# A change to a kernel

A Trainium2 kernel in Tile. Each change is traced through the code before it is run; then its result is given, and at the end why.

## The inputs

From the reference program:

~~~python
D_MODEL = 1024
BATCH = 1
SEQ = 128
DEPTH = 2
DEC_BATCH = 1
DEC_SEQ = 512
PAST_LEN = 128
GRID_W = 64
EPS = 1e-6
MLA_HEADS = 8
MLA_NOPE = 64
MLA_ROPE = 32
MLA_QK = MLA_NOPE + MLA_ROPE
MLA_V = 64
MLA_Q_RANK = 384
MLA_KV_RANK = 256
MLA_WIDTH = MLA_HEADS * MLA_V
ROPE_THETA = 10000.0
ATTN_BLOCK = 128
GDN_HEADS = 4
GDN_DK = 128
GDN_DV = 128
GDN_KW = GDN_HEADS * GDN_DK
GDN_VW = GDN_HEADS * GDN_DV
GDN_CHUNK = 64
CONV_W = 5
CM_GROUPS = 4
CM_CHUNK = 128
CM_WIDTH = 512
CM_GW = CM_WIDTH // CM_GROUPS
N_BRANCH = 3
BRANCH_W = 512
SPLIT_SIZES = (MLA_Q_RANK, MLA_KV_RANK, MLA_ROPE, MLA_WIDTH,
               2 * GDN_KW + GDN_VW, 2 * GDN_HEADS, 2 * GDN_HEADS, GDN_VW,
               CM_WIDTH, CM_WIDTH, CM_WIDTH, N_BRANCH * D_MODEL)
D_IN = sum(SPLIT_SIZES)
kernel_name = "hybrid_mla_gdn_chunkmlp_prefix_diffusion_step"
~~~

The reference program's inputs, by name, type and shape:

~~~text
x_prompt: float32 [1, 128, 1024]
x_sample: float32 [1, 512, 1024]
cache_ckv: float32 [1, 2, 128, 256]
cache_krope: float32 [1, 2, 128, 32]
state_gdn: float32 [1, 2, 2, 4, 128, 128]
c: float32 [1, 1024]
c_ctx: float32 [1024]
norm_g: float32 [2, 1024]
w_mod: float32 [2, 1024, 3072]
b_mod: float32 [2, 3072]
w_in: float32 [2, 1024, 7856]
q_a_norm: float32 [2, 384]
w_uq: float32 [2, 384, 768]
kv_a_norm: float32 [2, 256]
w_ukv: float32 [2, 256, 1024]
q_norm: float32 [2, 96]
k_norm: float32 [2, 96]
conv_w: float32 [2, 5, 1536]
a_log: float32 [2, 2, 4]
dt_bias: float32 [2, 2, 4]
gdn_onorm: float32 [2, 128]
cm_ln_g: float32 [2, 512]
cm_ln_b: float32 [2, 512]
w_s: float32 [2, 4, 128, 128]
b_s: float32 [2, 4, 128]
w_branch: float32 [2, 3, 512, 1024]
w_o: float32 [2, 1024, 1024]
~~~

## The kernel

This version passes the check below. Parts that the changes do not touch are left out, as marked.

~~~python
from contextlib import ExitStack
import concourse.bass as bass
import concourse.tile as tile
from concourse import mybir
from concourse._compat import with_exitstack
F32 = mybir.dt.float32
F32R = mybir.dt.float32r
I32 = mybir.dt.int32
AF = mybir.ActivationFunctionType
ALU = mybir.AluOpType
AX = mybir.AxisListType
PSUM = bass.MemoryType.PSUM
P = 128
NT = 640
NL = 512
HF = 320
KM = 8
DEPTH = 2
NB = {"G": 13, "V": 3, "qkv": 6, "C": 5, "D": 8, "ld": 1, "th": 4, "iv": 7, "Q": 8, "R": 12, "raw": 3, "hi": 3, "lo": 3}
EPS = 1e-6
HP = 100000
QK_SCALE = 96.0 ** -0.5
GELU_C = 0.7978845608028654
GELU_A = 0.044715
B_CQ, B_CKV, B_ZA, B_QKV, B_ZB, B_CU, B_CV, B_ZC, B_GL = 0, 3, 5, 9, 21, 25, 29, 33, 37
BLOCK_COLS = (
# ... lines 27 to 39 left out
def trunk_kernel(ctx: ExitStack, tc: tile.TileContext, a, o, depth=DEPTH, dump=None):
    nc = tc.nc
    V, S, G, PE = nc.vector, nc.scalar, nc.gpsimd, nc.tensor
    const = ctx.enter_context(tc.tile_pool(name="const", bufs=1))
    lay = ctx.enter_context(tc.tile_pool(name="lay", bufs=2))
    sb = ctx.enter_context(tc.tile_pool(name="sb", bufs=2))
    ps = ctx.enter_context(tc.tile_pool(name="ps", bufs=2, space=PSUM))
    uid = [0]
    def T(shape, tag, dt=F32, bufs=None, pool=None):
        uid[0] += 1
        kw = {} if bufs is None else {"bufs": bufs}
        return (pool or sb).tile(shape, dt, tag=tag, name=f"{tag}_{uid[0]}", **kw)
    def pdense():
        return T([P, 512], "dn", pool=ps, bufs=2)
    def pnorm():
        return T([P, 512], "p2", pool=ps, bufs=2)
    def p1():
        return T([P, 512], "mm", pool=ps, bufs=2)
    def p2():
        return T([P, 1024], "p2", pool=ps, bufs=2)
    def X(tag, shape, dt=F32):
        return T(shape, tag, dt, bufs=NB[tag])
    def rsqrt(v, y, w):
        V.tensor_scalar(w.bitcast(I32), v.bitcast(I32), 1, None, ALU.logical_shift_right)
        V.tensor_scalar(y.bitcast(I32), w.bitcast(I32), -1.0, float(0x5F3759DF), ALU.mult, ALU.add)
        for _ in range(3):
            V.tensor_tensor(w, v, y, ALU.mult)
            V.scalar_tensor_tensor(w, w, -0.5, y, ALU.mult, ALU.mult)
            V.scalar_tensor_tensor(y, w, 1.5, y, ALU.add, ALU.mult)
        return y
    def R(shape):
        return X("R", shape)
    def dbg(name, t):
        if dump and name in dump:
            nc.sync.dma_start(dump[name], t)
    def cload(name, shape):
        t = T(shape, "c_" + name, pool=const)
        nc.sync.dma_start(t, a[name])
        return t
    cc = cload("cc", [P, KM, 2])
    sel = cload("sel", [P, 2])
    ident = cload("ident", [P, P])
    dram = ctx.enter_context(tc.tile_pool(name="dram", bufs=1, space=bass.MemoryType.DRAM))
    xt = [None] * KM
    xsrc = [a["xT"][:, k, :] for k in range(KM)]
    masks = T([P, 5, P], "c_masks", pool=const)
    LE, GE, GT, LT, ONE = range(5)
    m01 = T([P, 2], "c_m01", pool=const)
    i16 = T([P, 16], "c_i16", pool=const)
    msk16 = T([P, 2, 32], "c_msk16", pool=const)
    cos = T([P, 6, 32], "c_cos", pool=const)
    sin = T([P, 6, 32], "c_sin", pool=const)
    s32 = T([P, KM, 32], "c_s32", pool=const)
    V.memset(s32, 0.0)
    cth = T([P, KM, 2], "c_cth", pool=const)
    S.activation(cth, cc, AF.Tanh, scale=0.5)
    V.scalar_tensor_tensor(cth, cth, 1.0, cc, ALU.add, ALU.mult)
    V.tensor_scalar(s32[:, :, 0:2], cth, 0.5, None, ALU.mult)
    def wload(src):
        w = X("raw", [P, 512])
        nc.sync.dma_start(w[:, 0 : src.shape[1]], src)
        return w
    def split_w(w, hi, lo):
        S.copy(hi, w)
        V.tensor_tensor(lo, w, hi, ALU.subtract)
    def wsplit(src, m=P):
        n = src.shape[1]
        w, hi, lo = wload(src), X("hi", [P, 512], F32R), X("lo", [P, 512], F32R)
        with tc.high_priority(HP):
            split_w(w[:, 0:n], hi[:, 0:n], lo[:, 0:n])
        return [(hi[:, c : c + m], lo[:, c : c + m]) for c in range(0, n, m)]
    def mm3(out, ah, al, bh, bl, start, stop):
        PE.matmul(out, ah, bh, start=start, stop=False)
        PE.matmul(out, ah, bl, start=False, stop=False)
        PE.matmul(out, al, bh, start=False, stop=stop)
    def dense(wk, xh, xl, evac, m=P):
        for hf in range(2):
            acc = pdense()
            cs = slice(hf * HF, hf * HF + HF)
            for k, (wh, wl) in enumerate(wk):
                mm3(acc[0:m, 0:HF], wh, wl, xh[k][:, cs], xl[k][:, cs], k == 0, k == len(wk) - 1)
            with tc.high_priority(HP):
                evac(acc[0:m, 0:HF], hf * HF, hf * HF + HF)
    class Mod:
        def __init__(self, l):
            self.l = l
            self.bm = T([P, 24], "bmod", pool=lay)
            nc.sync.dma_start(self.bm, a["b_mod"][l])
            self.ng = T([P, KM], "normg", pool=lay)
            nc.sync.dma_start(self.ng, a["norm_g"][l])
            self.raw = T([P, 24, 2], "mod", pool=lay)
            self.sc = T([P, KM, 2], "scale", pool=lay)
            self.gate = T([P, KM, 2], "gate", pool=lay)
        def block(self, j, tag="raw"):
            acc = pdense()
            for hf in range(2):
                w = X(tag, [P, 4, P])
                nc.sync.dma_start(w, a["w_mod"][self.l, j, hf])
                for q in range(4):
                    PE.matmul(acc[32 * q : 32 * q + 32, 0:P], s32[:, 4 * hf + q, :], w[:, q, :], start=(hf == 0), stop=(hf == 1), tile_position=(0, 32 * q))
            rows = X("Q", [P, P])
            S.copy(rows, acc[:, 0:P])
            pm = pdense()
            PE.matmul(pm[:, 0:2], rows, sel, start=True, stop=True)
            m = self.raw[:, j, :]
            S.activation(m, pm[:, 0:2], AF.Identity, bias=self.bm[:, j : j + 1])
            k = j % 8
            if j // 8 == 1:
                V.tensor_scalar(self.sc[:, k, :], m, 1.0, self.ng[:, k : k + 1], ALU.add, ALU.mult)
            if j // 8 == 2:
                V.tensor_scalar(self.gate[:, k, :], m, 0.25, None, ALU.mult)
    STREAMS = ((0, NL, 0), (NL, NT, 1))
    def norm_add(pn, k):
        sq = X("C", [P, NT])
        S.activation(sq, xt[k], AF.Square)
        for t in range(5):
            PE.matmul(pn[:, 8 * t : 8 * t + 1], sq[:, t * P : (t + 1) * P], masks[:, ONE, 0:1], start=(k == 0 and t == 0), stop=(k == KM - 1), skip_group_check=True)
    def make_h(pn, md):
        var, rstd = R([P, 5]), R([P, 5])
        V.tensor_scalar(var, pn[:, 0:40].rearrange("p (a b) -> p a b", b=8)[:, :, 0], 1.0 / 1024, EPS, ALU.mult, ALU.add)
        rsqrt(var, rstd, R([P, 5]))
        prs = p2()
        for t in range(5):
            PE.matmul(prs[:, t * P : (t + 1) * P], rstd[:, t : t + 1].broadcast_to([P, P]), ident, start=True, stop=True)
        hh, hl = [], []
        for k in range(KM):
            n = X("qkv", [P, NT])
            hi = T([P, NT], f"hh{k}", F32R, bufs=1)
            lo = T([P, NT], f"hl{k}", F32R, bufs=1)
            for c0, c1, s in STREAMS:
                V.scalar_tensor_tensor(n[:, c0:c1], xt[k][:, c0:c1], md.sc[:, k, s : s + 1], prs[:, c0:c1], ALU.mult, ALU.mult)
                S.activation(hi[:, c0:c1], n[:, c0:c1], AF.Identity, bias=md.raw[:, k, s : s + 1])
                V.scalar_tensor_tensor(lo[:, c0:c1], n[:, c0:c1], md.raw[:, k, s : s + 1], hi[:, c0:c1], ALU.add, ALU.subtract)
            hh.append(hi)
            hl.append(lo)
        return hh, hl
    def tanh2(psrc, tag="th"):
        t = X("th", [P, HF])
        S.activation(t, psrc, AF.Tanh, scale=0.5)
        return t
    def split2(f):
        hi = X("D", [P, NT], F32R)
        S.copy(hi, f)
        lo = X("D", [P, NT], F32R)
        V.tensor_tensor(lo, f, hi, ALU.subtract)
        return hi, lo
    def spill(t):
        uid[0] += 1
        d_ = dram.tile([P, NT], F32, tag=f"sp{uid[0]}", name=f"sp{uid[0]}")
        nc.sync.dma_start(d_, t)
        return d_
    def layer(l, md, hh, hl, fill):
        K = Kern()
        def lvec(name, shape, src=None):
            t = T(shape, "l_" + name, pool=lay)
            nc.sync.dma_start(t, a[name][l] if src is None else src)
            return t
        def win(b, evac):
            dense(wsplit(a["w_in"][l, b, 0]) + wsplit(a["w_in"][l, b, 1]), hh, hl, evac)
        smallT = X("C", [48, NT])
        dense(wsplit(a["w_small"][l], 48), hh, hl, lambda acc, c0, c1: V.tensor_copy(smallT[:, c0:c1], acc), m=48)
        pt = p1()
        for t in range(5):
            PE.transpose(pt[:, 48 * t : 48 * t + 48], smallT[:, t * P : (t + 1) * P], ident[0:48, 0:48])
        tok = T([P, 5, 48], "tok", bufs=1)
        V.tensor_copy(tok, pt[:, 0:240].rearrange("p (a b) -> p a b", b=48))
        nc.sync.dma_start(o["new_krope"][l], tok[:, 4, 0:32])
        alog = lvec("a_log", [P, 8], a["a_log"][l].partition_broadcast(P))
        dtb = lvec("dt_bias", [P, 8], a["dt_bias"][l].partition_broadcast(P))
        nea = T([P, 8], "nea", bufs=1)
        S.activation(nea, alog, AF.Exp)
        V.tensor_scalar(nea, nea, -1.0, None, ALU.mult)
        bc58 = lambda v: v.unsqueeze(1).broadcast_to([P, 5, 8])
        xa = T([P, 5, 8], "g_xa", bufs=1)
        V.tensor_tensor(xa, tok[:, :, 32:40], bc58(dtb), ALU.add)
        ya = T([P, 5, 8], "g_ya", bufs=1)
        S.activation(ya, xa, AF.Abs)
        S.activation(ya, ya, AF.Exp, scale=-1.0)
        za = T([P, 5, 8], "g_za", bufs=1)
        V.tensor_scalar(za, ya, 2.0, None, ALU.add)
        V.reciprocal(za, za)
        V.tensor_tensor(za, za, ya, ALU.mult)
        z2 = T([P, 5, 8], "g_z2", bufs=1)
        V.tensor_tensor(z2, za, za, ALU.mult)
        acc = T([P, 5, 8], "g_acc", bufs=1)
        V.tensor_scalar(acc, z2, 2.0 / 17, 2.0 / 15, ALU.mult, ALU.add)
        for n in (13, 11, 9, 7, 5, 3, 1):
            V.tensor_tensor(acc, acc, z2, ALU.mult)
            V.tensor_scalar(acc, acc, 2.0 / n, None, ALU.add)
        V.tensor_tensor(acc, acc, za, ALU.mult)
        V.tensor_scalar(xa, xa, 0.0, None, ALU.max)
        V.tensor_tensor(acc, acc, xa, ALU.add)
        g = T([P, 5, 8], "g_g", bufs=1)
        V.tensor_tensor(g, acc, bc58(nea), ALU.mult)
        beta = T([P, 5, 8], "g_beta", bufs=1)
        S.activation(beta, tok[:, :, 40:48], AF.Exp, scale=-1.0)
        V.tensor_scalar(beta, beta, 1.0, None, ALU.add)
        V.reciprocal(beta, beta)
        gflat = g.rearrange("p a b -> p (a b)")
        pg = p1()
        for j, m in enumerate((LE, GE, GT, LT, ONE)):
            PE.matmul(pg[:, 40 * j : 40 * j + 40], masks[:, m, :], gflat, start=True, stop=True)
        E = T([P, 5, 5, 8], "g_E", bufs=1)
        S.activation(E.rearrange("p a b c -> p (a b c)"), pg[:, 0:200], AF.Exp)
        nE = T([P, 2, 5, 8], "g_nE", bufs=1)
        V.tensor_scalar(nE, E[:, 0:2], -1.0, None, ALU.mult)
        dbg(f"E{l}", E)
        dbg(f"beta{l}", beta)
        convw = lvec("conv_w", [P, 12, 5])
        onorm = lvec("gdn_onorm", [P, 1])
        def conv_block(j, outs):
            buf = X("C", [P, NT + 8])
            G.memset(buf[:, 0:2], 0.0)
            G.memset(buf[:, 514:518], 0.0)
            G.memset(buf[:, 646:648], 0.0)
            def evac(acc, c0, c1):
                if c0 == 0:
                    S.copy(buf[:, 2:322], acc)
                else:
                    S.copy(buf[:, 322:514], acc[:, 0:192])
                    S.copy(buf[:, 518:646], acc[:, 192:320])
            win(B_QKV + j, evac)
            cv = X("C", [P, 644])
            S.activation(cv, buf[:, 0:644], AF.Copy, scale=convw[:, j, 0:1])
            for w in range(1, 5):
                V.scalar_tensor_tensor(cv, buf[:, w : w + 644], convw[:, j, w : w + 1], cv, ALU.mult, ALU.add)
            th = X("C", [P, 644])
            S.activation(th, cv, AF.Tanh, scale=0.5)
            V.scalar_tensor_tensor(outs[0], th[:, 0:512], 1.0, cv[:, 0:512], ALU.add, ALU.mult)
            V.scalar_tensor_tensor(outs[1], th[:, 516:644], 1.0, cv[:, 516:644], ALU.add, ALU.mult)
        brB = []
        def qkv_head(h):
            out = []
            for j in (h, 4 + h, 8 + h):
                t = X("qkv", [P, 5, P])
                conv_block(j, (t[:, 0:4, :], t[:, 4, :]))
                out.append(t)
            return out
        def gdn_head(h, qT, kT, vT):
            gx = [X("G", [P, 5, P]), X("G", [P, 5, P])]
            for d in range(2):
                for t in range(5):
# ... lines 282 to 317 left out
            at = [X("G", [P, 5, P]), X("G", [P, 5, P])]
            v5 = lambda p_: p_[:, 0:640].rearrange("p (a b) -> p a b", b=P)
            pgq, pgk = p2(), p2()
            for t in range(5):
# ... lines 322 to 329 left out
            Y = inverse(Bc, br2)
# ... lines 331 to 343 left out
            def vnew(d, t, rp):
                pvn = p1()
                PE.matmul(pvn[:, 0:P], Y[d][:, t, :], rp, start=True, stop=True)
                S.activation(vn[d][:, t, :], pvn[:, 0:P], AF.Copy, scale=br2[:, d, t : t + 1])
                if t != (3, 0)[d]:
                    vs = T([P, P], "Q", bufs=NB["Q"])
                    V.tensor_scalar(vs, pvn[:, 0:P], res[:, d, t : t + 1], None, ALU.mult)
                    return vs
            def att_out(t, acc_z):
                po = p1()
                PE.matmul(po[:, 0:P], at[0][:, t, :], vn[0][:, t, :], start=True, stop=False)
                PE.matmul(po[:, 0:P], at[1][:, t, :], vn[1][:, t, :], start=False, stop=True)
                if acc_z:
                    V.tensor_tensor(z[:, t, :], po[:, 0:P], z[:, t, :], ALU.add)
                else:
                    V.tensor_copy(z[:, t, :], po[:, 0:P])
            for d in range(2):
# ... lines 361 to 367 left out
            for step in range(4):
                for d in range(2):
                    t = step if d == 0 else 3 - step
                    col = 4 * d + h
                    pks = p1()
# ... lines 373 to 376 left out
                    if zdone[t] == 0:
                        S.activation(z[:, t, :], pks[:, P : 2 * P], AF.Copy, scale=E[:, d, t, col : col + 1])
                    else:
                        V.scalar_tensor_tensor(z[:, t, :], pks[:, P : 2 * P], E[:, d, t, col : col + 1], z[:, t, :], ALU.mult, ALU.add)
                    vs = vnew(d, t, rp)
# ... lines 382 to 412 left out
        def inverse(B, br2):
            u4 = lambda t_: t_.rearrange("p (d a) b -> p d a b", d=2)
            Br = X("iv", [P, 5, 32])
            for q in range(4):
# ... lines 417 to 423 left out
            MIR = [16 * (j // 16) + 15 - j % 16 for j in range(32)]
# ... lines 425 to 463 left out
            Y = [X("G", [P, 5, P]), X("G", [P, 5, P])]
            for d in range(2):
                G.memset(Y[d], 0.0)
            YT = X("iv", [P, 5, 64])
            G.memset(YT, 0.0)
            for q in range(4):
                qs = slice(32 * q, 32 * q + 32)
                S.copy(Y[0][qs, :, qs], Y2[qs, 0:5])
                V.tensor_copy(Y[1][qs, :, qs], Y2[qs, 5:10])
                d = 0 if q < 2 else 1
                c = 32 * (q % 2)
                (S.copy if q % 2 else V.tensor_copy)(YT[qs, :, c : c + 32], Y2T[qs, 5 * d : 5 * d + 5, :])
            pc = p2()
            for t in range(5):
# ... lines 478 to 494 left out
            for t in range(5):
                cs = slice(32 * t, 32 * t + 32)
                PE.matmul(pe[32:64, cs], Y2[32:64, t, :], t2[32:64, t, :], start=True, stop=True, tile_position=(32, 32))
                PE.matmul(pe[64:96, cs], Y2[64:96, 5 + t, :], t2[64:96, t, :], start=True, stop=True, tile_position=(64, 64))
            v3 = lambda p_, sl: p_[sl, 0:160].rearrange("p (a b) -> p a b", b=32)
            for b in range(2):
                s0, s1 = slice(64 * b, 64 * b + 32), slice(64 * b + 32, 64 * b + 64)
# ... lines 502 to 515 left out
                cs = slice(64 * t, 64 * t + 64)
                PE.matmul(pg_[lo_, cs], t3[up_, t, :], Y[0][up_, t, up_], start=True, stop=True, tile_position=(64, 0))
                PE.matmul(pg_[up_, cs], t3[lo_, t, :], Y[1][lo_, t, lo_], start=True, stop=True, tile_position=(0, 64))
            V.tensor_scalar(Y[0][lo_, :, up_], pg_[lo_, 0:320].rearrange("p (a b) -> p a b", b=64), -1.0, None, ALU.mult)
            V.tensor_scalar(Y[1][up_, :, lo_], pg_[up_, 0:320].rearrange("p (a b) -> p a b", b=64), -1.0, None, ALU.mult)
            return Y
        def silu_block(b, tag):
            zt = X(tag, [P, NT])
            def evac(acc, c0, c1):
                th = tanh2(acc)
                V.scalar_tensor_tensor(zt[:, c0:c1], th, 1.0, acc, ALU.add, ALU.mult)
            win(b, evac)
            return zt
        def gelu_block(b, tag):
            gt_ = T([P, NT], tag, bufs=1)
            def evac(acc, c0, c1):
                q_ = X("th", [P, HF])
                S.activation(q_, acc, AF.Square)
                V.scalar_tensor_tensor(q_, q_, 1.0 / GELU_A, acc, ALU.add, ALU.mult)
                S.activation(q_, q_, AF.Tanh, scale=GELU_C * GELU_A)
                V.scalar_tensor_tensor(gt_[:, c0:c1], q_, 1.0, acc, ALU.add, ALU.mult)
            win(b, evac)
            return gt_
        wsT = X("C", [P, 4, P])
        nc.sync.dma_start(wsT, a["w_sT"][l])
        bsb = X("C", [P, 512])
        nc.sync.dma_start(bsb, a["b_s"][l].partition_broadcast(P))
        lng = lvec("cm_ln_g", [P, 4])
        lnb = lvec("cm_ln_b", [P, 4])
        prs = pdense()
        PE.matmul(prs, masks[:, ONE, :], wsT.rearrange("p a b -> p (a b)"), start=True, stop=True)
        b2 = X("C", [P, 4, P])
        for q in range(4):
            V.scalar_tensor_tensor(b2[:, q, :], prs[:, q * P : (q + 1) * P], lnb[:, q : q + 1], bsb[:, q * P : (q + 1) * P], ALU.mult, ALU.add)
        lngh = T([P, 4], "lngh", bufs=1)
        V.tensor_scalar(b2, b2, 0.5, None, ALU.mult)
        V.tensor_scalar(lngh, lng, 0.5, None, ALU.mult)
        heads = [qkv_head(0), qkv_head(1)]
        gd = [gdn_head(0, *heads[0])]
        next(gd[0])
        gd.append(gdn_head(1, *heads[1]))
        next(gd[1])
        next(gd[0])
        next(gd[0], None)
        gv = [gelu_block(B_CV + q, f"ya{q}") for q in range(4)]
        heads.append(qkv_head(2))
        gd.append(gdn_head(2, *heads[2]))
        next(gd[2])
        next(gd[1])
        next(gd[1], None)
        vnt = []
        mv = T([P, 5, 2], "mv", bufs=1)
        for t in range(5):
            pt = pdense()
            for q in range(4):
                PE.transpose(pt[:, q * P : (q + 1) * P], gv[q][:, t * P : (t + 1) * P], ident)
            st6 = T([P, 6], "st6", bufs=2)
            V.bn_stats(st6, pt)
            V.bn_aggr(mv[:, t, :], st6)
            vx = X("D", [P, 512])
            S.copy(vx, pt)
            vnt.append(vx)
        lv = R([P, 5])
        V.tensor_scalar(lv, mv[:, :, 1], 4.0 * EPS, None, ALU.add)
        lrs = rsqrt(lv, R([P, 5]), R([P, 5]))
        for t in range(5):
            V.tensor_scalar(vnt[t], vnt[t], mv[:, t, 0:1], lrs[:, t : t + 1], ALU.subtract, ALU.mult)
        cu = [gelu_block(B_CU + q, f"ya{4 + q}") for q in range(4)]
        heads.append(qkv_head(3))
        gd.append(gdn_head(3, *heads[3]))
        next(gd[3])
        next(gd[2])
        next(gd[2], None)
        brC = []
        for q in range(4):
            zc = silu_block(B_ZC + q, "D")
            V.tensor_tensor(cu[q], cu[q], zc, ALU.mult)
            for t0, t1 in ((0, 4), (4, 5)):
                n, cs = t1 - t0, slice(t0 * P, t1 * P)
                psv = pdense()
                for t in range(t0, t1):
                    PE.matmul(psv[:, (t - t0) * P : (t - t0 + 1) * P], vnt[t][:, q * P : (q + 1) * P], wsT[:, q, :], start=True, stop=True)
                sv = X("ld", [P, 4, P])
                V.scalar_tensor_tensor(sv[:, 0:n, :], psv[:, 0 : n * P].rearrange("p (a b) -> p a b", b=P), lngh[:, q : q + 1],
                                       b2[:, q, :].unsqueeze(1).broadcast_to([P, n, P]), ALU.mult, ALU.add)
                V.tensor_tensor(cu[q][:, cs], cu[q][:, cs], sv[:, 0:n, :].rearrange("p a b -> p (a b)"), ALU.mult)
            brC.append(cu[q])
        next(gd[3])
        next(gd[3], None)
        yacc = []
        def branch(n, brs):
            bh, bl = [], []
            for q, f in enumerate(brs):
                if n < 2:
                    u = X("ld", [P, NT])
                    nc.sync.dma_start(u, f)
                    f = silu_block((B_ZA, B_ZB)[n] + q, "C")
                    V.tensor_tensor(f, f, u, ALU.mult)
                hi, lo = split2(f)
                bh.append(hi)
                bl.append(lo)
            for m in range(KM):
                ga = {}
                def ev1(acc, c0, c1):
                    ga[c0] = X("th", [P, HF])
                    S.activation(ga[c0], acc, AF.Tanh, scale=0.5)
                if fill:
                    fill.pop(0)()
                win(B_GL + 8 * n + m, ev1)
                first = len(yacc) <= m
                if first:
                    yacc.append(T([P, NT], f"ya{m}", bufs=1))
                y = yacc[m]
                def ev2(acc, c0, c1):
                    if first:
                        V.scalar_tensor_tensor(y[:, c0:c1], ga[c0], 1.0, acc, ALU.add, ALU.mult)
                    else:
                        V.scalar_tensor_tensor(ga[c0], ga[c0], 1.0, acc, ALU.add, ALU.mult)
                        V.tensor_tensor(y[:, c0:c1], y[:, c0:c1], ga[c0], ALU.add)
                dense(wsplit(a["w_branch"][l, n, m]), bh, bl, ev2)
        qa = lvec("q_a_norm", [P, 3])
        kva = lvec("kv_a_norm", [P, 2])
        qkn = lvec("qk_n", [64, 2])
        qv = T([96, 1], "qv", bufs=1)
        V.memset(qv[64:96, :], 1.0)
        V.tensor_tensor(qv[0:64, :], qkn[:, 0:1], qkn[:, 1:2], ALU.mult)
        qn32 = lvec("qn_rope", [P, 32], a["qn_rope"][l].partition_broadcast(P))
        kn32 = lvec("kn_rope", [P, 32], a["kn_rope"][l].partition_broadcast(P))
        tabs = []
        for w32 in (qn32, kn32):
            ct = T([P, 6, 32], "rt_c", bufs=2)
            V.tensor_tensor(ct, cos, w32.unsqueeze(1).broadcast_to([P, 6, 32]), ALU.mult)
            sw = T([P, 2, 2, 8], "rt_w", bufs=2)
            w4 = w32.rearrange("p (a b c) -> p a b c", a=2, b=2)
            V.tensor_copy(sw[:, :, 0, :], w4[:, :, 1, :])
            V.tensor_copy(sw[:, :, 1, :], w4[:, :, 0, :])
            stt = T([P, 6, 32], "rt_s", bufs=2)
            V.tensor_tensor(stt, sin, sw.rearrange("p a b c -> p (a b c)").unsqueeze(1).broadcast_to([P, 6, 32]), ALU.mult)
            tabs.append((ct, stt))
        ones1 = masks[:, ONE, 0:1]
        def lowrank(b0, n, norm, tag):
            his, los, sqs = [], [], []
            for j in range(n):
                hi = X("qkv" if n == 3 else "C", [P, NT], F32R)
                lo = X("qkv" if n == 3 else "C", [P, NT], F32R)
                sq = X("G", [P, NT])
                his.append(hi)
                los.append(lo)
                sqs.append(sq)
                def evac(acc, c0, c1):
                    S.activation(hi[:, c0:c1], acc, AF.Copy, scale=norm[:, j : j + 1])
                    V.scalar_tensor_tensor(lo[:, c0:c1], acc, norm[:, j : j + 1], hi[:, c0:c1], ALU.mult, ALU.subtract)
                    S.activation(sq[:, c0:c1], acc, AF.Square)
                    if tag == "ckv" and c0:
                        S.copy(ckvc[:, j, :], acc[:, 192:320])
                win(b0 + j, evac)
            pss = p1()
            for t in range(5):
                for j in range(n):
                    PE.matmul(pss[:, t : t + 1], sqs[j][:, t * P : (t + 1) * P], ones1, start=(j == 0), stop=(j == n - 1))
            return his, los, pss
        ckvc = T([P, 2, P], "iv", bufs=NB["iv"])
        cqh, cql, pss = lowrank(B_CQ, 3, qa, "cq")
        rqv = R([P, 5])
        V.tensor_scalar(rqv, pss[:, 0:5], 1.0 / 384, EPS, ALU.mult, ALU.add)
        rq = rsqrt(rqv, T([P, 5], "rq", bufs=1), R([P, 5]))
        rq2 = T([P, 5], "rq2", bufs=1)
        V.tensor_tensor(rq2, rq, rq, ALU.mult)
        V.tensor_scalar(rq2, rq2, 1.0 / 96, None, ALU.mult)
        ckh, ckl, pss = lowrank(B_CKV, 2, kva, "ckv")
        rkv = T([P, 6], "rkv", bufs=1)
        V.memset(rkv[:, 5:6], 1.0)
        rkvv = R([P, 5])
        V.tensor_scalar(rkvv, pss[:, 0:5], 1.0 / 256, EPS, ALU.mult, ALU.add)
        rsqrt(rkvv, rkv[:, 0:5], R([P, 5]))
        rkv2 = T([P, 6], "rkv2", bufs=1)
        V.tensor_tensor(rkv2, rkv, rkv, ALU.mult)
        V.tensor_scalar(rkv2, rkv2, 1.0 / 96, None, ALU.mult)
        pt = p1()
        cks = T([P, 2, P], "iv", bufs=NB["iv"])
        for j in range(2):
            V.tensor_scalar(cks[:, j, :], ckvc[:, j, :], kva[:, j : j + 1], None, ALU.mult)
            PE.transpose(pt[:, j * P : (j + 1) * P], cks[:, j, :], ident)
        nck = T([P, 256], "iv", bufs=NB["iv"])
        V.tensor_scalar(nck, pt[:, 0:256], rkv[:, 4:5], None, ALU.mult)
        nc.sync.dma_start(o["new_ckv"][l], nck)
        cch = T([P, 2, P], "iv", bufs=NB["iv"])
        nc.sync.dma_start(cch, a["cache_ckvT"][l])
        cchh = T([P, 2, P], "iv", F32R, bufs=NB["iv"])
        cchl = T([P, 2, P], "iv", F32R, bufs=NB["iv"])
        for j in range(2):
            S.copy(cchh[:, j, :], cch[:, j, :])
            V.tensor_tensor(cchl[:, j, :], cch[:, j, :], cchh[:, j, :], ALU.subtract)
        krt = T([P, 6, 32], "krt", bufs=1)
        V.tensor_copy(krt[:, 0:5, :], tok[:, :, 0:32])
        nc.sync.dma_start(krt[:, 5, :], a["cache_krope"][l])
        ksq = T([P, 6, 32], "ksq", bufs=1)
        V.tensor_tensor(ksq, krt, krt, ALU.mult)
# ... lines 714 to 725 left out
        def awsplit(src, n):
            w, hi, lo = X("G", [P, 576]), X("G", [P, 576], F32R), X("G", [P, 576], F32R)
            nc.sync.dma_start(w[:, 0:n], src)
            split_w(w[:, 0:n], hi[:, 0:n], lo[:, 0:n])
            return hi, lo
        def attn_pair(hp):
# ... lines 732 to 747 left out
            for j in range(2):
                sq = X("G", [P, 5, 96])
                S.activation(sq, qn[j], AF.Square)
                V.tensor_reduce(ss[:, j, :], sq, AX.X, ALU.add)
            bc25 = lambda v: v.unsqueeze(1).broadcast_to([P, 2, 5])
            V.tensor_tensor(ss, ss, bc25(rq2), ALU.mult)
            V.tensor_scalar(ss, ss, EPS, None, ALU.add)
# ... lines 755 to 772 left out
            for t in range(6):
                cs = slice(t * P, (t + 1) * P)
                pk = p1()
                for j in range(2):
                    js = slice(j * 256, (j + 1) * 256)
                    xh, xl = (ckh[j][:, cs], ckl[j][:, cs]) if t < 5 else (cchh[:, j, :], cchl[:, j, :])
                    mm3(pk[:, 0:256], xh, xl, wkh[:, js], wkl[:, js], j == 0, j == 1)
                p3 = pk[:, 0:256].rearrange("p (h c) -> p h c", h=2)
                for j in range(2):
                    S.copy(kn[j][:, t, 0:64], p3[:, j, 0:64])
                S.activation(Vt[:, t, :, :] if t < 5 else Vc, p3[:, :, 64:128], AF.Copy, scale=rkv[:, t : t + 1])
            ss = R([P, 2, 6])
            for j in range(2):
                sq = X("G", [P, 6, 64])
                S.activation(sq, kn[j][:, :, 0:64], AF.Square)
                V.tensor_reduce(ss[:, j, :], sq, AX.X, ALU.add)
            bc26 = lambda v: v.unsqueeze(1).broadcast_to([P, 2, 6])
            V.tensor_tensor(ss, ss, bc26(rkv2), ALU.mult)
            V.tensor_tensor(ss, ss, bc26(ssr), ALU.add)
# ... lines 792 to 804 left out
                dbg(f"kT{l}", kT[0])
            psc = p1()
            for j in range(2):
                PE.matmul(psc[:, j * P : (j + 1) * P], qT[j][:, 512:640], kT[j][:, 512:640], start=True, stop=True)
            mx = T([P, 2], "mx", bufs=2)
            V.tensor_reduce(mx, psc[:, 0:256].rearrange("p (h c) -> p h c", h=2), AX.X, ALU.max)
            V.tensor_scalar(mx, mx, -QK_SCALE, None, ALU.mult)
            pc = T([P, 2, P], "iv", bufs=NB["iv"])
            lc = T([P, 2], "lsum", bufs=2)
            for j in range(2):
                S.activation(pc[:, j, :], psc[:, j * P : (j + 1) * P], AF.Exp, scale=QK_SCALE, bias=mx[:, j : j + 1], accum_out=lc[:, j : j + 1])
            V.reciprocal(lc, lc)
            V.tensor_tensor(pc, pc, lc.unsqueeze(2).broadcast_to([P, 2, P]), ALU.mult)
            ptc = p1()
            for j in range(2):
                PE.transpose(ptc[:, j * P : (j + 1) * P], pc[:, j, :], ident)
            pcT = T([P, 2, P], "iv", bufs=NB["iv"])
            S.copy(pcT, ptc[:, 0:256].rearrange("p (h c) -> p h c", h=2))
            oa = X("G", [P, NT])
            for qt in range(4):
                qs = slice(qt * P, (qt + 1) * P)
                PT = []
                for j in range(2):
                    psS = p2()
                    PE.matmul(psS[:, 0:512], qT[j][:, qs], kT[j][:, 0:512], start=True, stop=True)
                    PE.matmul(psS[:, 512:640], qT[j][:, qs], kTc[:, j, :], start=True, stop=True)
                    mx = T([P, 1], "mx1", bufs=3)
                    V.tensor_reduce(mx, psS[:, 0:640], AX.X, ALU.max)
                    V.tensor_scalar(mx, mx, -QK_SCALE, None, ALU.mult)
                    pp = X("G", [P, NT])
                    ls = T([P, 1], "ls1", bufs=3)
                    S.activation(pp, psS[:, 0:640], AF.Exp, scale=QK_SCALE, bias=mx[:, 0:1], accum_out=ls[:, 0:1])
                    V.reciprocal(ls, ls)
                    V.tensor_scalar(pp, pp, ls[:, 0:1], None, ALU.mult)
                    pst = p2()
                    for kt in range(5):
                        PE.transpose(pst[:, kt * P : (kt + 1) * P], pp[:, kt * P : (kt + 1) * P], ident)
                    pT = X("G", [P, 5, P])
                    S.copy(pT.rearrange("p a b -> p (a b)"), pst[:, 0:640])
                    PT.append(pT)
                po = p1()
                for kt in range(5):
                    for e in range(2):
                        es = slice(64 * e, 64 * e + 64)
                        PE.matmul(po[es, 0:P], Vt[:, kt, e, :] if kt < 4 else Vc[:, e, :], PT[e][:, kt, :],
                                  start=(kt == 0), stop=(kt == 4), tile_position=(0, 64 * e))
                S.copy(oa[:, qs], po[:, 0:P])
            po = p1()
            for e in range(2):
                es = slice(64 * e, 64 * e + 64)
                PE.matmul(po[es, 0:128], Vt[:, 4, e, :], pcT[:, e, :], start=True, stop=True, tile_position=(0, 64 * e))
            S.copy(oa[:, 512:640], po[:, 0:128])
            brA.append(spill(oa))
        for hp in range(4):
            attn_pair(hp)
        branch(2, brC)
        branch(1, brB)
        branch(0, brA)
        yh, yl = [], []
        for k in range(KM):
            hi_ = T([P, NT], f"hh{k}", F32R, bufs=1)
            S.copy(hi_, yacc[k])
            lo_ = T([P, NT], f"hl{k}", F32R, bufs=1)
            V.tensor_tensor(lo_, yacc[k], hi_, ALU.subtract)
            yh.append(hi_)
            yl.append(lo_)
        last = l == depth - 1
        pn = None if last else pnorm()
        for m in range(KM):
            wk = wsplit(a["w_o"][l, m, 0]) + wsplit(a["w_o"][l, m, 1])
            xo = X("ld", [P, NT])
            nc.sync.dma_start(xo, xsrc[m])
            xn = T([P, NT], f"ya{m}", bufs=1)
            def evac(acc, c0, c1):
                cuts = ((0, c1, 0),) if c0 == 0 else ((c0, NL, 0), (NL, c1, 1))
                for b0, b1, s in cuts:
                    V.scalar_tensor_tensor(xn[:, b0:b1], acc[:, b0 - c0 : b1 - c0], md.gate[:, m, s : s + 1], xo[:, b0:b1], ALU.mult, ALU.add)
            dense(wk, yh, yl, evac)
            if last:
                nc.sync.dma_start(o["y"][:, m, :], xn)
            else:
                xt[m] = xn
                xsrc[m] = spill(xn)
                norm_add(pn, m)
        return pn
    for k in range(KM):
        xt[k] = T([P, NT], f"ya{k}", bufs=1)
        nc.sync.dma_start(xt[k], a["xT"][:, k, :])
    for name, t in (("masks", masks), ("m01", m01), ("i16", i16), ("msk16", msk16), ("cos", cos), ("sin", sin)):
        nc.sync.dma_start(t, a[name])
    mods = [Mod(l) for l in range(depth)]
    pn = pnorm()
    for k in range(KM):
        norm_add(pn, k)
    for k in range(KM):
        mods[0].block(k, "G")
        mods[0].block(8 + k, "G")
    for l in range(depth):
        hh, hl = make_h(pn, mods[l])
        fill = [] if l else [lambda j=j: mods[0].block(j) for j in range(16, 24)]
        if l + 1 < depth:
            nxt = [lambda j=j: mods[l + 1].block(j) for j in range(24)]
            fill = [(lambda f=nxt[3 * i : 3 * i + 3], g=g: [u() for u in [g] + f]) for i, g in enumerate(fill)]
        pn = layer(l, mods[l], hh, hl, fill)
def shape_constants(np):
    p = np.arange(128)
    f = lambda x: np.ascontiguousarray(x, dtype=np.float32)
    le = p[:, None] <= p[None, :]
    masks = np.stack([le, le.T, ~le, ~le.T, np.ones((128, 128), bool)], 1)
    masks[:, 2] = p[:, None] > p[None, :]
    masks[:, 3] = p[:, None] < p[None, :]
    low = (p % 32) < 16
    m01 = np.stack([low, ~low], 1)
    i16 = (p[:, None] % 16) == np.arange(16)[None, :]
    c32 = np.arange(32)
    msk16 = np.stack([low[:, None] & (c32 >= 16)[None, :], (~low)[:, None] & (c32 < 16)[None, :]], 1)
    sel = (p[:, None] % 32) == np.arange(2)[None, :]
    inv = np.float32(10000.0) ** (-np.arange(8, dtype=np.float32) / np.float32(8))
    tok = np.arange(512)
    ang = np.stack([(tok // 64).astype(np.float32)[:, None] * inv, (tok % 64).astype(np.float32)[:, None] * inv], 1)
    cs, sn = np.cos(ang), np.sin(ang)
    cos = np.stack([cs, cs], 2).reshape(4, 128, 32)
    sin = np.stack([-sn, sn], 2).reshape(4, 128, 32)
    cos = np.concatenate([cos, np.ones((2, 128, 32))], 0).transpose(1, 0, 2)
    sin = np.concatenate([sin, np.zeros((2, 128, 32))], 0).transpose(1, 0, 2)
    return {"ident": f(np.eye(128)), "masks": f(masks), "m01": f(m01), "i16": f(i16), "msk16": f(msk16),
            "sel": f(sel), "cos": f(cos), "sin": f(sin)}
def lay_out(np, x):
    f = np.ascontiguousarray
    L = DEPTH
    A = {k: np.asarray(v) for k, v in x.items()}
    d = shape_constants(np)
    toks = np.concatenate([A["x_sample"][0], A["x_prompt"][0]], 0)
    d["xT"] = f(toks.T.reshape(8, 128, 640).transpose(1, 0, 2))
    d["cc"] = f(np.stack([A["c"][0], A["c_ctx"]], 1).reshape(8, 128, 2).transpose(1, 0, 2))
    d["w_mod"] = f(A["w_mod"].reshape(L, 2, 4, 128, 24, 128).transpose(0, 4, 1, 3, 2, 5))
    d["b_mod"] = f(A["b_mod"].reshape(L, 24, 128).transpose(0, 2, 1))
    d["norm_g"] = f(A["norm_g"].reshape(L, 8, 128).transpose(0, 2, 1))
    w = A["w_in"]
    cols = np.concatenate([np.arange(s, s + 128) for s in BLOCK_COLS])
    d["w_in"] = f(w[:, :, cols].reshape(L, 2, 4, 128, len(BLOCK_COLS), 128).transpose(0, 4, 1, 3, 2, 5)).reshape(L, len(BLOCK_COLS), 2, 128, 512)
    small = np.concatenate([w[:, :, 640:672], w[:, :, 2720:2736]], 2)
    d["w_small"] = f(small.reshape(L, 8, 128, 48).transpose(0, 2, 1, 3)).reshape(L, 128, 384)
    d["w_uq"] = f(A["w_uq"].reshape(L, 3, 128, 4, 192).transpose(0, 3, 2, 1, 4)).reshape(L, 4, 128, 576)
    d["w_ukv"] = f(A["w_ukv"].reshape(L, 2, 128, 4, 256).transpose(0, 3, 2, 1, 4)).reshape(L, 4, 128, 512)
    d["w_branch"] = f(A["w_branch"].reshape(L, 3, 4, 128, 8, 128).transpose(0, 1, 4, 3, 2, 5)).reshape(L, 3, 8, 128, 512)
    d["w_o"] = f(A["w_o"].reshape(L, 2, 4, 128, 8, 128).transpose(0, 4, 1, 3, 2, 5)).reshape(L, 8, 2, 128, 512)
    d["q_a_norm"] = f(A["q_a_norm"].reshape(L, 3, 128).transpose(0, 2, 1))
    d["kv_a_norm"] = f(A["kv_a_norm"].reshape(L, 2, 128).transpose(0, 2, 1))
    d["qk_n"] = f(np.stack([A["q_norm"][:, 0:64], A["k_norm"][:, 0:64]], 2))
    d["qn_rope"] = f(A["q_norm"][:, 64:96])
    d["kn_rope"] = f(A["k_norm"][:, 64:96])
    d["conv_w"] = f(A["conv_w"].reshape(L, 5, 12, 128).transpose(0, 3, 2, 1))
    d["a_log"] = f(A["a_log"].reshape(L, 8))
    d["dt_bias"] = f(A["dt_bias"].reshape(L, 8))
    d["gdn_onorm"] = f(A["gdn_onorm"].reshape(L, 128, 1))
    d["cm_ln_g"] = f(A["cm_ln_g"].reshape(L, 4, 128).transpose(0, 2, 1))
    d["cm_ln_b"] = f(A["cm_ln_b"].reshape(L, 4, 128).transpose(0, 2, 1))
    d["w_sT"] = f(A["w_s"].transpose(0, 3, 1, 2))
    d["b_s"] = f(A["b_s"].reshape(L, 512))
    d["cache_ckvT"] = f(A["cache_ckv"][0].reshape(L, 128, 2, 128).transpose(0, 3, 2, 1))
    d["cache_krope"] = f(A["cache_krope"][0])
    d["state"] = f(A["state_gdn"][0])
    return d
OUTS = {"y": (128, 8, 640), "new_ckv": (2, 128, 256), "new_krope": (2, 128, 32), "new_state": (2, 2, 4, 128, 128)}
def kernel(**inputs):
    import numpy as np
    import concourse.bacc as bacc
    from concourse.bass_utils import run_bass_kernel_spmd
    arrays = lay_out(np, inputs)
    nc = bacc.Bacc("TRN2", target_bir_lowering=False, num_devices=1)
    a = {k: nc.dram_tensor(f"in_{k}", v.shape, mybir.dt.from_np(v.dtype), kind="ExternalInput").ap() for k, v in arrays.items()}
    o = {k: nc.dram_tensor(f"out_{k}", s, F32, kind="ExternalOutput").ap() for k, s in OUTS.items()}
    with tile.TileContext(nc) as tc:
        trunk_kernel(tc, a, o)
    r = run_bass_kernel_spmd(nc, [{f"in_{k}": v for k, v in arrays.items()}], core_ids=[0]).results[0]
    y = r["out_y"].transpose(2, 1, 0).reshape(640, 1024)
    return (
        np.ascontiguousarray(y[512:])[None],
        np.ascontiguousarray(y[:512])[None],
        np.asarray(r["out_new_ckv"])[None],
        np.asarray(r["out_new_krope"])[None],
        np.asarray(r["out_new_state"])[None],
    )
~~~

## The check

Each version is built for the chip and then run in the instruction-level simulator with its race detector on. The run must end, and the outputs must be finite and agree with the reference within bounds. A version can fail by a data race, a semaphore race, a deadlock, NaN or inf, wrong values, a read of memory that it has not written, or a refusal by the build. The simulator fills memory that was never written with NaN and refuses most reads of bytes that still belong to an earlier tile. Tile gives a tile its slot at its first write; tiles of one tag take their slots in the order in which the code first writes them, while other ready work may be reordered; a deadlock over slots is found when the kernel is built. The race detector takes semaphore waits and drains, with what follows from them, as order. Queue order serves between TensorE's matmuls and transposes, except in the row-tile case below; on another engine it does not order a compute instruction's write after an earlier compute instruction's read, whatever the distance. It also counts as data races, when nothing orders them, two engines on one PSUM bank and 32-partition quadrant, reads included; two matmuls from different row tiles of one tiling mode into one bank and quadrant; and two Pool instructions in which different Q7 cores both read or both write the same 16 partitions, the cores being counted from each operand's start partition. A wait on an engine's compute instruction covers its earlier compute instructions. Most reads of SBUF or PSUM bytes last written under another tensor's name are refused, padding included.

## Change 1, to the kernel above

~~~diff
--- before.py
+++ after.py
@@ -137,7 +137,7 @@
                 nc.sync.dma_start(w, a["w_mod"][self.l, j, hf])
                 for q in range(4):
                     PE.matmul(acc[32 * q : 32 * q + 32, 0:P], s32[:, 4 * hf + q, :], w[:, q, :], start=(hf == 0), stop=(hf == 1), tile_position=(0, 32 * q))
-            rows = X("Q", [P, P])
+            rows = T([P, P], "mrow", bufs=1)
             S.copy(rows, acc[:, 0:P])
             pm = pdense()
             PE.matmul(pm[:, 0:2], rows, sel, start=True, stop=True)
@@ -188,6 +188,7 @@
         d_ = dram.tile([P, NT], F32, tag=f"sp{uid[0]}", name=f"sp{uid[0]}")
         nc.sync.dma_start(d_, t)
         return d_
+    mods = []
     def layer(l, md, hh, hl, fill):
         K = Kern()
         def lvec(name, shape, src=None):
@@ -619,8 +620,10 @@
                 def ev1(acc, c0, c1):
                     ga[c0] = X("th", [P, HF])
                     S.activation(ga[c0], acc, AF.Tanh, scale=0.5)
-                if fill:
-                    fill.pop(0)()
+                for _ in range(2 if len(fill) > 24 else 1):
+                    if fill:
+                        u, j = fill.pop(0)
+                        mods[u].block(j)
                 win(B_GL + 8 * n + m, ev1)
                 first = len(yacc) <= m
                 if first:
@@ -892,7 +895,7 @@
         nc.sync.dma_start(xt[k], a["xT"][:, k, :])
     for name, t in (("masks", masks), ("m01", m01), ("i16", i16), ("msk16", msk16), ("cos", cos), ("sin", sin)):
         nc.sync.dma_start(t, a[name])
-    mods = [Mod(l) for l in range(depth)]
+    mods.extend(Mod(l) for l in range(depth))
     pn = pnorm()
     for k in range(KM):
         norm_add(pn, k)
@@ -901,10 +904,9 @@
         mods[0].block(8 + k, "G")
     for l in range(depth):
         hh, hl = make_h(pn, mods[l])
-        fill = [] if l else [lambda j=j: mods[0].block(j) for j in range(16, 24)]
+        fill = [] if l else [(0, j) for j in range(16, 24)]
         if l + 1 < depth:
-            nxt = [lambda j=j: mods[l + 1].block(j) for j in range(24)]
-            fill = [(lambda f=nxt[3 * i : 3 * i + 3], g=g: [u() for u in [g] + f]) for i, g in enumerate(fill)]
+            fill += [(l + 1, j) for j in range(24)]
         pn = layer(l, mods[l], hh, hl, fill)
 def shape_constants(np):
     p = np.arange(128)
~~~

### Trace

1. The diff, hunk by hunk.
   - `Mod.block`: `rows` moves from `X("Q", [P, P])` (tag "Q", 8 buffers) to `T([P, P], "mrow", bufs=1)`, a new SBUF tag with one slot of 512 bytes per partition. The "dn" PSUM banks are untouched.
   - `mods = []` is created before `layer` is defined.
   - `branch`: one `fill.pop(0)()` per `m` becomes one or two pops of a pair `(u, j)`, each followed by `mods[u].block(j)`.
   - `mods = [...]` becomes `mods.extend(...)`.
   - `fill` becomes a flat list of pairs: 8 for layer 0's gates, plus 24 for the next layer when there is one.

2. The new tag "mrow". The writer is `S.copy(rows, acc[:, 0:P])`, all 128 by 128 elements. The reader is `PE.matmul(pm[:, 0:2], rows, sel, ...)`, which follows it directly. Does `acc` hold data in all rows? The q loop writes partitions 32q to 32q+31 for q = 0..3, from `s32[:, 4 * hf + q, :]`, which is 32 columns wide, so all 128 partitions are written. ScalarE may read PSUM and write fp32 to SBUF, and TensorE reads SBUF, so the operands are legal.

3. Can one slot lock up? Block b+1's `S.copy` is the first write of the next "mrow" tile and waits for block b's `pm` matmul. That matmul needs block b's copy, `sel`, and a "dn" slot. For blocks run back to back, the "dn" sequence is acc(b), pm(b), acc(b+1), pm(b+1) over two slots: acc(b+1) takes acc(b)'s slot after the copy of `rows(b)`, and pm(b+1) takes pm(b)'s slot after the `S.activation` that reads it. Each wait points at an earlier instruction of the code, so no cycle forms. Tile derives the semaphore for the slot's reuse from the recorded reader. Growth is 512 bytes per partition and "Q" keeps its 8 buffers for its other users; the total cannot be formed, because tiles in the left-out lines count.

4. The names. `mods` is an empty list when `layer` is defined, and is filled by `mods.extend` before the first call to `mods[0].block`. Both `Mod(0)` and `Mod(1)` exist before `layer` runs. Inside `branch`, `u` was also the loaded "ld" tile in the loop over `brs`. That loop has ended before the `m` loop assigns `u` an integer, and neither `ev1` nor `ev2` reads `u` or `j`. The late-binding question also closes, since the pair carries plain integers.

5. The fill list before the change, for a baseline. With depth 2 and l = 0, it had 8 entries, each running one layer-0 gate block and three layer-1 blocks. `branch(2, brC)` ran 8 trips of `m` and popped all 8 entries, so 8 + 24 = 32 blocks ran.

6. The fill list after the change. It has 8 + 24 = 32 pairs: (0,16) to (0,23), then (1,0) to (1,23). The trips available are three branches of `KM` = 8, so 24. The pop count is `2 if len(fill) > 24 else 1`, with `range(...)` evaluated once per trip.
   - Trip 1 starts at 32, pops 2, leaves 30: (0,16), (0,17).
   - Trip 2 leaves 28, trip 3 leaves 26, trip 4 leaves 24: (0,22), (0,23) are the last two.
   - Trip 5 starts at 24, which is not greater than 24, so it pops one: (1,0), leaves 23.
   - Trip 8, the last of branch 2, leaves 20: (1,3).
   - Trip 16, the last of branch 1, leaves 12: (1,11).
   - Trip 24, the last of branch 0, leaves 4: (1,19).

   Total pops: 4 × 2 + 20 × 1 = 28, against 32 pairs.

7. Is the remainder (1,20) to (1,23) run elsewhere? The printed code uses `fill` only in `branch`. After layer 0 returns, the loop sets `fill = []` for l = 1, and since `l + 1 < depth` is false nothing is added. The old list is dropped. The left-out parts of `gdn_head`, `inverse` and `attn_pair` are not printed; the diff changes the entries from callables to pairs and shows the one consuming site, so no unseen consumer is assumed.

8. What do those four blocks write? For j = 20..23, `k = j % 8` gives 4..7 and `j // 8 == 2`, so each writes `self.gate[:, k, :]`. The tile is `T([P, KM, 2], "gate", pool=lay)`, with two buffers: `mods[0].gate` and `mods[1].gate` take one slot each. For layer 1, pairs (1,16) to (1,19) write columns k = 0..3; columns k = 4..7 of `mods[1].gate` have no writer. The columns `raw[:, 20:24, :]` also stay unwritten, but only block j itself reads those.

9. Are they read? In layer 1's output loop `evac` executes `V.scalar_tensor_tensor(xn[:, b0:b1], acc[...], md.gate[:, m, s : s + 1], xo[...], ALU.mult, ALU.add)` for m = 0..7, with `md = mods[1]`. For m = 0..3 the scalar is written. For m = 4 the pointer scalar is `md.gate[:, 4, 0:1]`, bytes 32 to 35 of the tile's row, which no instruction wrote. The slot belongs to tag "gate" alone and layer 0's gate has the other slot, so no older data stands there. The Trainium skill's page on VectorE describes a `[P, 1]` scalar as an operand read once per partition, so the instruction really reads these bytes.

10. The remaining readers of modulation. `make_h(pn, mods[1])` reads `md.sc[:, k, ...]` for k = 0..7, from j = 8..15, and `md.raw[:, k, ...]` from j = 0..7. Pairs (1,0) to (1,15) run in trips 5 to 20 of layer 0, before `make_h` is traced, so those are complete. Layer 0's gates come from trips 1 to 4, before the output loop of layer 0, so they are complete too.

11. Weighing. The "mrow" slot, the names and layer 0's data all close. The shortfall of four pops is certain on every schedule, since it is fixed by Python counting at build time. Its first effect is the VectorE read of `mods[1].gate[:, 4, 0:1]` in layer 1's output loop, bytes never written. NaN in `y` would be the later sign of the same fault; the read of unwritten memory comes first. No other fault is met before it. The forecast is a failure by a read of memory that was never written.

Verdict before the run: it reads memory that it has not written, or goes out of bounds (chance of passing: 3 in 100).

### Result

The version read memory that it had not written, or went out of bounds.

~~~text
RuntimeError: Attempt to read data for sbuf tensor gate_29_122 (id: 34) accessed memory that's uninitialized
~~~

## Trying a fix

Steps 6 to 9 found this fault: 28 pops against 32 pairs. In `gate_29_122`, 29 is the `uid` count of `mods[1].gate`, whose columns 4 to 7 stay unwritten. A repair needs 8 double pops in 24 trips; the threshold `24` allows 4, so that number is the place.

~~~diff
--- before.py
+++ after.py
@@ -621,5 +621,5 @@
                     ga[c0] = X("th", [P, HF])
                     S.activation(ga[c0], acc, AF.Tanh, scale=0.5)
-                for _ in range(2 if len(fill) > 24 else 1):
+                for _ in range(2 if len(fill) > 16 else 1):
                     if fill:
                         u, j = fill.pop(0)
~~~

With threshold 16, trips 1 to 8 pop two each and take 32 pairs to 16; trips 9 to 24 pop the other 16, ending with (1,23). Layer 0's gates finish by trip 4. No tile or space is added, and the slot order of "mrow" and "dn" still only points backwards. The remaining risk is a second fault hidden by the unwritten read, such as one in the new interleaving, which seems small. Chance of passing: 94 in 100.

The patched version passed the check.

The pass confirms that 8 double and 16 single pops empty the list, and that no second fault was hidden in the simulator; the patched version was not run on a chip. The patch cures the fault, adds no order beyond the blocks owed, and keeps the flat list. It gives up nothing of the change. By the code, a drain of `fill` after `branch(0, brA)` would also serve; it was not run. The "mrow" hunk was not tested alone.

## Why change 1 failed

The deciding rule comes from the check: a version can fail by a read of memory that it has not written. Before the change these lines were safe because each of the 8 entries ran four blocks, so `branch(2, brC)` alone emptied the list whatever the later trips did.

On a chip (not run) `evac` would multiply by whatever those bytes held, so layer 1's `y` would be wrong for m = 4..7; this follows from the code.

The trace in hindsight. The forecast was right, and by the real cause. Step 6 decided it, and steps 8 and 9 carried the shortfall to its reader in `evac`; recounted, their numbers hold. Step 7 rested on the printed code for its claim that no other consumer of `fill` exists, and the runs agree with that. The result settles that a read of unwritten memory is met first. The patched version, which leaves the "mrow" hunk as it was, also bears out steps 2 and 3 on that slot in the simulator.

To carry over. When a list of deferred work is drained by a loop with a limited number of trips, count the pops over all trips against the list's length, and find who reads what the undrained items would have written.
